# A change to a kernel

A Trainium2 kernel in raw Bass. Each change is traced through the code before it is run; then its result is given, and at the end why.

## The inputs

From the reference program:

~~~python
D_MODEL = 1024
BATCH = 1
SEQ = 512
DEPTH = 1
CHUNK = 64
HEAD_DIM = 64
D_A = 384
HEADS_A = D_A // HEAD_DIM
D_B = 256
HEADS_B = D_B // HEAD_DIM
D_C = 384
HEADS_C = D_C // HEAD_DIM
D_MIX = D_A + D_B + D_C
IN_COLS = 2 * D_A + 3 * D_B + 2 * D_C
CONV_A_WIDTH = 31
CONV_B_WIDTH = 3
SG_BLOCK = 128
PEER_HEADS = 8
D_KEY = 256
N_KEYS = 128
N_EXPERTS = N_KEYS * N_KEYS
TOPK = 16
PEER_BLOCK = 128
PLE_DIM = 256
EPS = 1e-6
D_MIX_2 = D_MODEL
SB_HEADS = 8
SB_HEAD_DIM = 64
SB_WIDTH = SB_HEADS * SB_HEAD_DIM
POOL_WINDOWS = (2, 4, 8, 16)
POOL_GROUPS = len(POOL_WINDOWS)
POOL_WIDTH = D_MIX_2 - SB_WIDTH
POOL_GROUP_DIM = POOL_WIDTH // POOL_GROUPS
IN_PROJ_COLS = 3 * SB_WIDTH + POOL_WIDTH
Q_BLOCK = 128
N_MEM = 256
MEM_HEADS = 4
MEM_HEAD_DIM = D_MODEL // MEM_HEADS
N_EXPERTS_2 = 32
TOP_K = 4
D_FF = D_MODEL
SWIGLU_LIMIT = 7.0
SWIGLU_ALPHA = 1.702
MOE_BLOCK = 128
RMS_EPS = 1e-5
_drawn_inputs = setup_inputs
def setup_inputs(seed=0):
    out = dict(first_inputs(seed))
    for name, value in second_inputs(seed + 1).items():
        if name != "x":
            out[name + "_2"] = value
    return out
def setup_inputs(seed=0):
    import zlib
    import numpy as np
    out = dict(_drawn_inputs(seed))
    spreads = {}
    factors = {'ln_c_b': 2.682,
     'g_mem_q_2': 2.695,
     'b_expert_in_2': 8.0,
     'b_expert_out_2': 8.0,
     'ln_a_b': 2.706,
     'g_ple': 2.695,
     'g_ffn': 3.083}
    for name, (base, spread) in spreads.items():
        noise = np.random.default_rng([zlib.crc32(name.encode()), seed]).standard_normal(out[name].shape)
        drawn = base * np.exp(spread * noise) if base else spread * noise
        out[name] = jnp.asarray(drawn.astype(out[name].dtype))
    for name, factor in factors.items():
        out[name] = (out[name] * factor).astype(out[name].dtype)
    return out
~~~

## The kernel

This version passes the check below. Parts that the changes do not touch are left out, as marked.

~~~python
from contextlib import ExitStack
import numpy as np
import concourse.bass as bass
from concourse import mybir
ALU = mybir.AluOpType
ACT = mybir.ActivationFunctionType
F32 = mybir.dt.float32
BF16 = mybir.dt.bfloat16
I32 = mybir.dt.int32
U32 = mybir.dt.uint32
AX = mybir.AxisListType.X
P = 128
S = 512
D = 1024
NT = S // P
KD = D // P
NC = 512
D_A, D_B, D_C = 384, 256, 384
TA, TB, TC = D_A // P, D_B // P, D_C // P
# ... lines 20 to 22 left out
HH = 16
PH = 8
NK = 128
TOPK = 16
# ... lines 27 to 30 left out
PADU = 16
# ... lines 32 to 34 left out
NE = 32
EK = 4
# ... lines 37 to 39 left out
NBP = 48
LEAST_LIVE = S * EK // P
GRP = 8
LOWEST = -3.0e38
# ... lines 44 to 50 stand in the diff
_Q = {}
_n = 0
for _name, _w in (("g_mix", KD), ("conv_a_w", TA * WA), ("conv_a_b", TA), ("ln_a_g", TA), ("ln_a_b", TA),
# ... lines 54 to 58 left out
def constants():
# ... lines 60 to 62 left out
    def put(name, a):
        o, w = _C[name]
        c[:, o:o + w] = a
    put("ident", p == m)
    put("lt", p < m)
    put("gt", p > m)
# ... lines 69 to 75 stand in the diff
    put("rcount", np.concatenate([1.0 / np.minimum(t + 1, w) for w in WINS])[None, :])
    put("eps", np.array([[EPS1, EPS2]]))
    return c
# ... lines 79 to 86 left out
def build(nc, t, out):
    ctx = ExitStack()
    with ctx:
        def sb(name, shape, dt=F32):
            return ctx.enter_context(nc.sbuf_tensor(name, shape, dt))
        def sem(name):
            return ctx.enter_context(nc.semaphore(name))
        wring = [sb(f"wring{i}", [P, KD * NC]) for i in range(4)]
        X = sb("work", [P, 4 * KD * NC])
        h = sb("h", [P, NT, D])
        aT = sb("aT", [P, KD, S])
        tok = sb("tok", [P, NT, D])
# ... lines 99 to 102 left out
        stat = sb("stat", [P, 64])
        bank = ctx.enter_context(nc.psum_tensor("banks", [P, 8, NC], F32))
        def const(name, lo=0, hi=None):
            o, w = _C[name]
            return cst[:, o + lo:o + (w if hi is None else hi)]
        def param(name, lo=0, hi=None):
            o, w = _Q[name]
# ... lines 110 to 116 stand in the diff
        act_done = sem("act_done")
        pool_done = sem("pool_done")
        first_in = sem("first_in")
        late_in = sem("late_in")
# ... lines 121 to 124 left out
        def steps(eng, labels):
            s = Steps(at[eng], labels)
            at[eng] = s.end()
            return s
        def cols(w, lo, n=NC, k=KD):
# ... lines 130 to 150 left out
        def dense(jobs, before_sp=None, after_dve=None):
            pe = steps("pe", range(len(jobs)))
            dv = steps("dve", [j for j, job in enumerate(jobs) if job[3] == "dve"])
            ac = steps("act", [j for j, job in enumerate(jobs) if job[3] == "act"])
# ... lines 155 to 161 left out
                def _(sp):
                    if before_sp:
                        before_sp(sp)
                    for c, j in last_of.items():
                        sp.wait_ge(pe_done, pe[j])
                        load_chunk(sp, c + 4)
                @block.tensor
                def _(eng):
                    seen = set()
                    for j, (c, mms, _, _, _, _) in enumerate(jobs):
                        if c not in seen:
                            wait_chunk(eng, c)
                            seen.add(c)
                        if j >= 8:
                            eng.wait_ge(*evacuated(j - 8))
                        for i, (dst, lhsT, rhs, start, stop) in enumerate(mms):
                            mm = nc.tensor.matmul(dst(j % 8), lhsT, rhs, start=start, stop=stop)
                        mm.then_inc(pe_done, 1)
# ... lines 180 to 188 left out
                def _(eng):
                    evacuate(eng, "dve", dv, dve_done)
                @block.scalar
                def _(eng):
                    evacuate(eng, "act", ac, act_done)
        def whole(n=NC, rows=P):
            return lambda b: bank[0:rows, b, 0:n]
        def t_job(c, col, src, n, who, evac, after=None, m=P):
# ... lines 197 to 200 left out
        def tok_job(c, col, n, src, tt, who, evac, after=None):
# ... lines 202 to 206 left out
        def normalise(src, ntt, eps_col, gain, dst, dstT, row=None, row_ap=None, sp_work=None):
            ac = steps("act", [("sq", i) for i in range(ntt)] + ["sd"] + [("out", k) for k in range(1, KD, 2)])
# ... lines 209 to 216 left out
                def _(sp):
                    if row_ap is not None:
                        sp.dma_start(grow[:, :], row_ap.to_broadcast([P, D])).then_inc(row_in, 16)
                    if sp_work:
                        sp_work(sp)
                @block.scalar
                def _(eng):
                    for i in range(ntt):
                        nc.scalar.activation(dst[:, i, :], src[:, i, :], ACT.Square,
                                             accum_out=ss[:, i:i + 1]).then_inc(act_done, 1)
                    eng.wait_ge(act_done, ac["sq", ntt - 1])
                    nc.scalar.activation(sd, ss, ACT.Sqrt, scale=1.0 / D,
                                         bias=const("eps", eps_col, eps_col + 1)).then_inc(act_done, 1)
                    for k in range(1, KD, 2):
                        eng.wait_ge(pe_done, pe[k])
                        g = 1.0 if gain is None else gain[:, k:k + 1]
                        nc.scalar.activation(dstT[:, k, 0:ntt * P], bank[:, k, 0:ntt * P], ACT.Copy,
                                             scale=g).then_inc(act_done, 1)
# ... lines 235 to 258 left out
                def _(eng):
                    for k in range(KD):
                        for i in range(ntt):
                            if k == 0:
                                eng.wait_ge(dve_done, dv["scale", i])
                            mm = nc.tensor.transpose(bank[:, k, i * P:(i + 1) * P], dst[:, i, k * P:(k + 1) * P], ident)
                        mm.then_inc(pe_done, 1)
        def final_norm(src, eps_col, row_ap, dst, junk, done_sp=None):
            ac = steps("act", [("sq", i) for i in range(NT)] + ["sd"])
# ... lines 268 to 273 left out
                def _(sp):
                    sp.dma_start(grow[:, :], row_ap.to_broadcast([P, D])).then_inc(row_in, 16)
                    if done_sp:
                        done_sp(sp, dv)
                @block.scalar
                def _(eng):
                    for i in range(NT):
                        nc.scalar.activation(junk[:, i, :], src[:, i, :], ACT.Square,
                                             accum_out=ss[:, i:i + 1]).then_inc(act_done, 1)
                    eng.wait_ge(act_done, ac["sq", NT - 1])
                    nc.scalar.activation(sd, ss, ACT.Sqrt, scale=1.0 / D,
                                         bias=const("eps", eps_col, eps_col + 1)).then_inc(act_done, 1)
                @block.vector
                def _(eng):
                    eng.wait_ge(act_done, ac["sd"])
                    nc.vector.reciprocal(rstd, sd).then_inc(dve_done, 1)
                    eng.wait_ge(dve_done, dv["rstd"])
                    eng.wait_ge(row_in, row_at)
                    for i in range(NT):
                        nc.vector.scalar_tensor_tensor(out=dst[:, i, :], in0=src[:, i, :], scalar=rstd[:, i:i + 1],
                                                       in1=grow[:, :], op0=ALU.mult, op1=ALU.mult).then_inc(dve_done, 1)
        def add_to_h(tt, lo, n=NC):
# ... lines 296 to 300 left out
        def region(lo, n):
            return X[:, lo:lo + n]
# ... lines 303 to 322 left out
        VAL, GATE, BG, CG, XB, U = 0, TA, 2 * TA, 2 * TA + TB, 2 * TA + 2 * TB, 2 * TA + 3 * TB
        with nc.Block() as block:
            @block.sync
            def _(sp):
                sp.dma_start(h[:, :, :], t["x"][0].rearrange("(t p) d -> p t d", p=P)).then_inc(first_in, 16)
                sp.dma_start(cst[:, :], t["consts"][:, :]).then_inc(first_in, 16)
                sp.dma_start(par[:, :], t["params"][:, :]).then_inc(first_in, 16)
                load_chunk(sp, 0)
                load_chunk(sp, 1)
                sp.dma_start(wsT[:, :, :], t["w_s_T"][:, :, :]).then_inc(late_in, 16)
                sp.dma_start(lnc[:, 0:D_C], t["ln_c_g"][0:1, :].to_broadcast([P, D_C])).then_inc(late_in, 16)
                sp.dma_start(lnc[:, D_C:2 * D_C], t["ln_c_b"][0:1, :].to_broadcast([P, D_C])).then_inc(late_in, 16)
                load_chunk(sp, 2)
                load_chunk(sp, 3)
                sp.wait_ge(first_in, 48)
# ... lines 338 to 347 left out
        VJ = 8 + NT - 1
        NJ = len(jobs)
# ... lines 350 to 353 left out
        def over(x, n):
            return x.rearrange("p (g o) -> p g o", o=1).to_broadcast([P, x.shape[1], n])
# ... lines 356 to 358 left out
        dv = steps("dve", [("pad", c) for c in range(TA)] + [("glu", c) for c in range(TA)]
                   + [x for k in range(WA) for x in V_LN.get(k, []) + [("tap", k, c) for c in range(TA)]]
                   + [("u1", i) for i in range(TC)] + [("u2", i) for i in range(TC)]
                   + [("am", c) for c in range(TA)] + [("ar", c) for c in range(TA)]
                   + [("as", c) for c in range(TA)])
        ac = steps("act", [x for j in range(NJ) for x in [("z", j)] + (["vsq"] if j == VJ + 1 else [])
# ... lines 365 to 367 left out
        po = steps("pool", ["ws", "pad"] + [("g", c) for c in range(TB)]
                   + [("t", k, c) for k in range(WB) for c in range(TB)]
                   + [("s", k, c) for k in range(1, WB) for c in range(TB)] + [("out", c) for c in range(TB)])
        with nc.Block() as block:
            @block.sync
            def _(sp):
                for c in range(5):
                    sp.wait_ge(pe_done, pe["z", max(j for j in range(NJ) if jobs[j][0] == c)])
                    load_chunk(sp, C_IN + c + 4)
# ... lines 377 to 468 left out
            def _(eng):
# ... lines 470 to 483 left out
                eng.wait_ge(act_done, ac["z", NJ - 1])
                eng.wait_ge(dve_done, dv["vb"])
                eng.wait_ge(pool_done, po["ws"])
# ... lines 487 to 498 left out
                for c in range(TA):
                    eng.wait_ge(act_done, ac["asq", c])
                    if c == 0:
                        eng.wait_ge(dve_done, dv["u1", TC - 1])
                        eng.wait_ge(dve_done, dv["am", TA - 1])
# ... lines 504 to 506 left out
            def _(eng):
                eng.wait_ge(late_in, mixer_at)
                eng.tensor_tensor(wsT[:, :, :], wsT[:, :, :],
                                  const("wsmask").rearrange("p (o i) -> p o i", o=1).to_broadcast([P, HC, P]),
                                  ALU.mult).then_inc(pool_done, 1)
                eng.memset(yb_in[:, :, 0:WB - 1], 0.0).then_inc(pool_done, 1)
                for c in range(TB):
                    eng.wait_ge(act_done, ac["z", made[XB + c]])
                    eng.tensor_tensor(yb_in[:, c, WB - 1:LB], zT[:, CG + c, :], zT[:, XB + c, :], ALU.mult).then_inc(pool_done, 1)
                eng.wait_ge(pool_done, po["g", TB - 1])
                dst = [zT[:, CG:CG + TB, :], zT[:, XB:XB + TB, :], yb_t]
                for k in range(WB):
                    for c in range(TB):
                        w = param("conv_b_w", c * WB + k, c * WB + k + 1)
                        eng.tensor_scalar(dst[k][:, c, :], yb_in[:, c, k:k + S], w, None, ALU.mult).then_inc(pool_done, 1)
                for k in range(1, WB):
                    for c in range(TB):
                        eng.wait_ge(pool_done, po["t", k, c] if k == 1 else po["s", k - 1, c])
                        if k > 1:
                            eng.wait_ge(pool_done, po["t", k, c])
                        eng.tensor_tensor(dst[0][:, c, :], dst[0][:, c, :], dst[k][:, c, :], ALU.add).then_inc(pool_done, 1)
                for c in range(TB):
# ... lines 529 to 545 stand in the diff
                for c in range(2):
                    sp.wait_ge(pe_done, pe["q", 4 * c + 3])
                    load_chunk(sp, C_Q + c + 4)
            @block.tensor
            def _(eng):
                eng.wait_ge(late_in, keys_at)
                for g in range(HH + 1):
                    if g < HH:
                        if g % 4 == 0:
                            wait_chunk(eng, C_Q + g // 4)
                        if g >= 4:
                            eng.wait_ge(act_done, ac["q", g - 4])
# ... lines 558 to 562 left out
                    if g:
                        s = g - 1
                        eng.wait_ge(act_done, ac["q", s])
# ... lines 566 to 572 left out
            def _(eng):
                for g in range(HH):
                    eng.wait_ge(pe_done, pe["q", g])
                    if g >= 4:
                        eng.wait_ge(pe_done, pe["s", g - 4])
                    nc.scalar.activation(qT[:, g % 4, :], bank[:, g % 4, :], ACT.Copy).then_inc(act_done, 1)
            @block.vector
            def _(eng):
                for g in range(HH):
# ... lines 582 to 593 stand in the diff
        cq = region(o + 1024, 2 * PH * TOPK).bitcast(U32)
        cf = region(o + 1280, 2 * PH * TOPK)
        ef = region(o + 1536, 2 * PH * TOPK)
        sm = region(o + 1792, 2 * PH)
        ce = region(o + 1808, PH * TOPK).rearrange("p (h k) -> p h k", h=PH)
        GK = PH * TOPK
        gates = sb("gates", [P, (NT + 1) * GK])
        eidx = sb("eidx", [P, (NT + 1) * GK], I32)
        top = sem("top_steps")
# ... lines 603 to 605 left out
        def top_program():
            prog = []
            def step(need, f):
# ... lines 609 to 625 stand in the diff
        c4 = cand.rearrange("p h (i j) -> p h i j", i=TOPK)
        for hd in range(PH):
            s = step(last, lambda hd=hd: nc.vector.tensor_tensor(
                c4[:, hd], kv4[:, hd, 0, :].rearrange("p (i o) -> p i o", o=1).to_broadcast([P, TOPK, TOPK]),
                kv4[:, hd, 1, :].rearrange("p (o j) -> p o j", o=1).to_broadcast([P, TOPK, TOPK]), ALU.add))
# ... lines 631 to 640 left out
        for half in range(2):
# ... lines 642 to 645 left out
            for hd in range(PH):
                s5 = step(s4, lambda half=half, hd=hd: nc.vector.tensor_tensor(
                    hot4[:, hd], hot4[:, hd],
                    kf4[:, hd, half, :].rearrange("p (o i) -> p o i", o=1).to_broadcast([P, TOPK, TOPK]), ALU.mult))
            s6 = step(s5, lambda half=half: nc.vector.tensor_reduce(ef[:, half * GK:(half + 1) * GK], hot3, AX, ALU.add))
        IDX = step(s6, None)
        SUB = step(lastc, lambda: nc.vector.tensor_tensor(
            ce, cv, cv[:, :, 0:1].to_broadcast([P, PH, TOPK]), ALU.subtract))
        s7 = step(SUB, lambda: nc.vector.tensor_reduce(sm[:, 0:PH], ce, AX, ALU.add))
# ... lines 655 to 662 stand in the diff
                    eng.wait_ge(top, need - (need > SUB))
                if n + 1 == first:
                    ins = nc.vector.tensor_copy(SW, X[:, bass.ds(tile * (HH * NK), HH * NK)]
                                                .rearrange("p (g k) -> p g k", g=HH))
# ... lines 667 to 676 left out
                ins.then_inc(differ if n + 1 == SUB else top, 1)
            eng.wait_ge(top, NSTEP - 1)
            eng.sem_clear(top)
            eng.sem_inc(picked, 1)
        def exponentials(eng, tile):
            eng.wait_ge(differ, tile + 1)
            nc.scalar.activation(ce, ce, ACT.Exp).then_inc(exps, 1)
# ... lines 684 to 690 stand in the diff
        slot = [wring[C_PE % 4 + j // 4][:, j % 4 * D:(j % 4 + 1) * D] for j in range(GRP)]
        assert (C_PG % 4, (C_PG + 1) % 4, C_PE % 4) == (3, 0, 1) and GRP == 8
        work = aT[:, :, :].rearrange("p k s -> p (k s)")
# ... lines 694 to 726 left out
        with nc.Block() as block:
            @block.gpsimd
            def _(eng):
                def gather(rows, tt, g, side, v):
                    ix = cur[:, side * GRP:(side + 1) * GRP]
                    eng.tensor_copy(ix, eidx[:, bass.ds(tt * GK + g * GRP, GRP)]).then_inc(cur_ready, 1)
                    eng.wait_ge(cur_ready, turn(tt, g, v) + 1)
                    eng.sem_inc(pool_turn, 1)
                    for j in range(GRP):
                        eng.wait_ge(slot_used[j], turn(tt, g, v) + 1)
                        eng.sem_inc(pool_turn, 1)
                        eng.indirect_dma_start(slot[j], None, rows, bass.IndirectOffsetOnAxis(ap=ix[:, j:j + 1], axis=0))\
                           .then_inc(row_in_slot[j], 16)
                with eng.Fori(0, NT) as tt:
                    eng.wait_ge(picked, tt + 1)
                    eng.sem_inc(pool_turn, 1)
# ... lines 743 to 820 left out
                        mm = nc.tensor.matmul(bank[:, n, :], const("zero"), tok[:, 0, n * NC:(n + 1) * NC],
                                              start=True, stop=False, skip_group_check=True)
# ... lines 823 to 849 left out
        dv = steps("dve", range(NT))
        with nc.Block() as block:
            @block.vector
            def _(eng):
                for tt in range(NT):
                    nc.vector.tensor_tensor(h[:, tt, :], h[:, tt, :], gsb[:, tt, :], ALU.add).then_inc(dve_done, 1)
# ... lines 856 to 887 left out
        ZBANK, ABANK, OBANK, GBANK = 0, 3, 6, 7
# ... lines 889 to 900 left out
        dvl = [("z", 0), ("sp", 0), ("mask", 0, 0), ("mask", 0, 1)]
# ... lines 902 to 916 left out
        dv = steps("dve", dvl + ["srec"] + [("sn", k) for k in range(4)])
        ac = steps("act", acl + [("sq", 3), "ssd"])
# ... lines 919 to 922 left out
        po = steps("pool", ["upad"] + pool_labels)
        with nc.Block() as block:
            @block.sync
            def _(sp):
                sp.dma_start(wpool, t["w_pool_2"][0].rearrange("g c e -> c g e")).then_inc(row_in, 16)
                for i in range(LEAST_LIVE, NBP, NT):
                    sp.dma_start(y_dram[i * P:(i + NT) * P, :].rearrange("(t p) d -> p t d", p=P), h[:, :, :])\
                      .then_inc(rows_filled, 16)
                sp.wait_ge(rows_filled, 16 * (NBP - LEAST_LIVE) // NT)
            @block.gpsimd
            def _(eng):
                eng.memset(uT[:, :, 0:PADU], 0.0).then_inc(pool_done, 1)
                prev = po["upad"]
                for g, win in enumerate(WINS):
                    src = uT[:, g, :]
                    step_ = 1
                    for i in range(nsum[g]):
                        dst = pl[i % 2]
                        lo = 2 * step_ - 1
# ... lines 942 to 945 left out
                        src = dst
                        step_ *= 2
                    dst = pooled[g]
# ... lines 949 to 956 left out
            def _(eng):
# ... lines 958 to 965 left out
                def sums_of(hd):
# ... lines 967 to 969 left out
                    for i in range(4):
                        for j in range(i, 4):
                            dst = zpart(ABANK, i)[:, (j - i) * P:]
# ... lines 973 to 987 left out
                        mm = nc.tensor.matmul(bank[:, b, :], const("ones"), sqs[k], start=k % 4 == 0, stop=k % 4 == 3)
# ... lines 989 to 1010 left out
            def _(eng):
# ... lines 1012 to 1028 left out
                def deviation(n, b, name):
# ... lines 1030 to 1032 left out
                    dst = v2[:, 0, :] if n == 0 else qk[:, 0, :]
# ... lines 1034 to 1120 left out
            def _(sp):
                sp.dma_start(mem[:, :, :], t["mem_2"][0].rearrange("(t p) d -> p t d", p=P)).then_inc(late_in, 16)
                sp.wait_ge(late_in, mem_at)
# ... lines 1124 to 1144 left out
        dv = steps("dve", [x for u in range(8) for x in (("max", u), ("neg", u))] + ["rec"]
                   + [("p", u) for u in range(8)] + [("t", k) for k in range(0, 8, 2)] + [("o", c) for c in range(0, 8, 2)])
        ac = steps("act", [("e", u, j) for u in range(8) for j in range(2)]
                   + [("t", k) for k in range(1, 8, 2)] + [("o", c) for c in range(1, 8, 2)])
        with nc.Block() as block:
# ... lines 1150 to 1180 left out
            def _(eng):
# ... lines 1182 to 1191 left out
                for u, (tt, half) in enumerate(units):
                    pr = prob[:, tt, 2 * half:2 * half + 2, :]
                    nc.vector.tensor_tensor(pr, pr, over(ri[:, 2 * u:2 * u + 2], NMEM), ALU.mult).then_inc(dve_done, 1)
# ... lines 1195 to 1201 left out
            def _(eng):
                for u, (tt, half) in enumerate(units):
                    eng.wait_ge(dve_done, dv["neg", u])
                    for j in range(2):
                        nc.scalar.activation(prob[:, tt, 2 * half + j, :], bank[:, u, j * NMEM:(j + 1) * NMEM], ACT.Exp,
                                             scale=SCALE, bias=nmx[:, 2 * u + j:2 * u + j + 1],
                                             accum_out=rs[:, 2 * u + j:2 * u + j + 1]).then_inc(act_done, 1)
                for k in range(1, 8, 2):
                    eng.wait_ge(pe_done, pe["t", k // TM, k % TM])
                    nc.scalar.activation(pTt[:, k // TM, k % TM, :], bank[:, k, :], ACT.Copy).then_inc(act_done, 1)
                for c in range(1, 8, 2):
                    eng.wait_ge(pe_done, pe["o", c])
                    nc.scalar.activation(mixT[:, c, :], bank[:, c, :], ACT.Copy).then_inc(act_done, 1)
# ... lines 1215 to 1223 left out
        r_at = at["late"]
        def router_loads(sp):
            sp.dma_start(wr[:, :, :], t["w_router_2"][0].rearrange("(k p) e -> p k e", p=P)).then_inc(late_in, 16)
            sp.dma_start(br[:, :], t["b_router_2"][0:1, :].to_broadcast([P, NE])).then_inc(late_in, 16)
            for i in range(3):
                sp.dma_start(bexp[i * NE:(i + 1) * NE, :], t["b_expert"][:, :]).then_inc(late_in, 16)
        normalise(h, NT, 1, None, tok, aT, row=grow, row_ap=t["g_ffn_2"][0:1, :], sp_work=router_loads)
        lg = region(o, NT * NE).rearrange("p (t e) -> p t e", t=NT)
        o += NT * NE
        tv = region(o, NT * 8).rearrange("p (t k) -> p t k", t=NT)
# ... lines 1234 to 1236 left out
        tf = region(o, NT * 8).rearrange("p (t k) -> p t k", t=NT)
        o += NT * 8
        oh = region(o, NT * EK * NE).rearrange("p (t k e) -> p t k e", t=NT, k=EK)
        o += NT * EK * NE
        oh2 = region(o, NT * EK * NE).rearrange("p (t k e) -> p t k e", t=NT, k=EK)
        o += NT * EK * NE
        M = region(o, NT * NE).rearrange("p (t e) -> p t e", t=NT)
        o += NT * NE
        R = region(o, NT * NE)
        o += NT * NE
        q4 = region(o, NT * NE)
# ... lines 1248 to 1259 stand in the diff
        o += NE
        bst = region(o, NE)
        o += NE
        cmpb = region(o, NBP * NE).rearrange("p (b e) -> p b e", b=NBP)
        o += NBP * NE
        bh = region(o, 3 * D // 2).bitcast(BF16)[0:3 * NE, :]
# ... lines 1266 to 1291 stand in the diff
        o = 2 * KD * NC
        xg = region(o, D)
        gsb_ = region(o + D, D)
# ... lines 1295 to 1323 left out
        def load_w1(sp, e, c):
            sp.dma_start(w1s[c], we1[bass.ds(e, 1), :, GU[c]:GU[c] + NC]
                         .rearrange("o (k p) n -> p (o k) n", p=P)).then_inc(w1_in[c], 16)
# ... lines 1327 to 1346 stand in the diff
                eng.wait_ge(late_in, r_at)
                for tt in range(NT):
                    for k in range(KD):
                        mm = nc.tensor.matmul(bank[:, 0, tt * NE:(tt + 1) * NE], aT[:, k, tt * P:(tt + 1) * P], wr[:, k, :],
# ... lines 1351 to 1363 stand in the diff
                eng.wait_ge(dve_done, dv["tsub"])
                nc.scalar.activation(tv[:, :, EK:2 * EK], tv[:, :, EK:2 * EK], ACT.Exp).then_inc(act_done, 1)
            @block.vector
            def _(eng):
                eng.wait_ge(late_in, r_at)
                eng.wait_ge(pe_done, pe["lg"])
                nc.vector.tensor_tensor(lg, bank[:, 0, 0:NT * NE].rearrange("p (t e) -> p t e", t=NT),
                                        over_t(br[:, :]), ALU.add).then_inc(dve_done, 1)
                eng.wait_ge(dve_done, dv["lg"])
                for i in range(NT):
                    nc.vector.max(tv[:, i, :], lg[:, i, :]).then_inc(dve_done, 1)
                for i in range(NT):
                    eng.wait_ge(dve_done, dv["mx", i])
# ... lines 1377 to 1391 stand in the diff
                eng.wait_ge(dve_done, dv["oh", NT - 1])
                nc.vector.tensor_reduce(M, oh.rearrange("p t k e -> p t e k"), AX, ALU.add).then_inc(dve_done, 1)
                eng.wait_ge(pe_done, pe["cnt"])
                cnt = bank[:, 2, 0:NE]
                nc.vector.tensor_scalar(nb, cnt, 0.0, None, ALU.is_gt).then_inc(dve_done, 1)
                prev, a, b = "nb0", nb, nb2
                for j in range(1, 4):
# ... lines 1399 to 1401 left out
                    prev, a, b = f"nb{j}", b, a
                eng.wait_ge(dve_done, dv["nb3"])
                nc.vector.tensor_tensor_scan(out=bend, data0=const("ones", 0, NE), data1=a, initial=0.0,
                                             op0=ALU.mult, op1=ALU.add).then_inc(dve_done, 1)
                eng.wait_ge(dve_done, dv["bend"])
# ... lines 1407 to 1419 stand in the diff
                eng.wait_ge(dve_done, dv["q1"])
                nc.vector.tensor_scalar(tq, R, float(2 * P), None, ALU.is_ge).then_inc(dve_done, 1)
                eng.wait_ge(dve_done, dv["q2"])
                nc.vector.tensor_tensor(q4, q4, tq, ALU.add).then_inc(dve_done, 1)
                eng.wait_ge(dve_done, dv["q2a"])
                nc.vector.tensor_scalar(tq, R, float(3 * P), None, ALU.is_ge).then_inc(dve_done, 1)
                eng.wait_ge(dve_done, dv["q3"])
                nc.vector.tensor_tensor(q4, q4, tq, ALU.add).then_inc(dve_done, 1)
                eng.wait_ge(dve_done, dv["q3a"])
                nc.vector.scalar_tensor_tensor(out=R, in0=q4, scalar=float(-P), in1=R, op0=ALU.mult, op1=ALU.add)\
                  .then_inc(dve_done, 1)
# ... lines 1431 to 1472 stand in the diff
                with eng.If(b + ahead < n):
                    body(b)
                with eng.Else():
                    eng.nop()
            return n
        with nc.Block() as block:
# ... lines 1479 to 1493 left out
            def _(eng):
                def gather(col, turn):
                    eng.tensor_copy(curs, slots[:, col]).then_inc(curs_ready, 1)
                    eng.wait_ge(curs_ready, turn)
                    eng.sem_inc(pool_turn, 1)
# ... lines 1499 to 1501 left out
                def body(b):
                    eng.wait_ge(x_t, b * 2 + 2)
                    eng.sem_inc(pool_turn, 1)
# ... lines 1505 to 1585 left out
            def _(eng):
# ... lines 1587 to 1589 left out
                    nc.vector.tensor_scalar(ohb, cst[0:3 * NE, _C["emod"][0]:_C["emod"][0] + P],
                                            blkf[0:3 * NE, col], None, ALU.is_equal).then_inc(oh_ready, 1)
# ... lines 1592 to 1596 left out
                def body(b):
                    for half in range(2):
                        lo, hi = half * NC, (half + 1) * NC
# ... lines 1600 to 1618 left out
        dv = steps("dve", [(k, tt) for k in range(EK) for tt in range(NT)])
        with nc.Block() as block:
            @block.gpsimd
            def _(eng):
                for n in range(NT * EK):
                    k, tt = n // NT, n % NT
                    if n >= 8:
                        eng.wait_ge(dve_done, dv[(n - 8) // NT, (n - 8) % NT])
                    eng.indirect_dma_start(got[n % 8], None, y_dram,
                                           bass.IndirectOffsetOnAxis(ap=srow[:, tt * EK + k:tt * EK + k + 1], axis=0))\
                       .then_inc(got_in[n % 8], 16)
            @block.vector
            def _(eng):
                for n in range(NT * EK):
                    k, tt = n // NT, n % NT
                    eng.wait_ge(got_in[n % 8], 16 * (n // 8 + 1))
                    if k:
                        eng.wait_ge(dve_done, dv[k - 1, tt])
                    nc.vector.scalar_tensor_tensor(out=h[:, tt, :], in0=got[n % 8], scalar=gk[:, tt * EK + k:tt * EK + k + 1],
                                                   in1=h[:, tt, :], op0=ALU.mult, op1=ALU.add).then_inc(dve_done, 1)
# ... lines 1639 to 1681 left out
~~~

## The check

Each version is built for the chip and then run in the instruction-level simulator with its race detector on. The run must end, and the outputs must be finite and agree with the reference within bounds. A version can fail by a data race, a semaphore race, a deadlock, NaN or inf, wrong values, a read of memory that it has not written, or a refusal by the build. The simulator fills memory that was never written with NaN and refuses most reads of bytes that still belong to an earlier tile. The race detector takes semaphore waits and drains, with what follows from them, as order. Queue order serves between TensorE's matmuls and transposes, except in the row-tile case below; on another engine it does not order a compute instruction's write after an earlier compute instruction's read, whatever the distance. It also counts as data races, when nothing orders them, two engines on one PSUM bank and 32-partition quadrant, reads included; two matmuls from different row tiles of one tiling mode into one bank and quadrant; and two Pool instructions in which different Q7 cores both read or both write the same 16 partitions, the cores being counted from each operand's start partition. A wait on an engine's compute instruction covers its earlier compute instructions. Most reads of SBUF or PSUM bytes last written under another tensor's name are refused, padding included.

## Change 1, to the kernel above

~~~diff
--- before.py
+++ after.py
@@ -44,7 +44,7 @@
 _C = {}
 _n = 0
 for _name, _w in (("ident", P), ("lt", P), ("gt", P), ("ones", P), ("bones", P), ("wsmask", P),
-                  ("iota", NBP), ("tok", NT), ("emod", P), ("rcount", 4 * PADU), ("zero", P), ("eps", 2)):
+                  ("iota", P), ("tok", NT), ("emod", P), ("rcount", 4 * PADU), ("zero", P), ("eps", 2)):
     _C[_name] = (_n, _w)
     _n += _w
 NCONST = _n
@@ -69,7 +69,7 @@
     put("ones", 1.0)
     put("bones", (p // HD == m // HD) / HD)
     put("wsmask", p // HD <= m // HD)
-    put("iota", np.arange(NBP)[None, :])
+    put("iota", m)
     put("tok", p + P * np.arange(NT)[None, :])
     put("emod", p % NE + 0 * m)
     t = np.arange(PADU)
@@ -110,7 +110,6 @@
             return par[:, o + lo:o + (w if hi is None else hi)]
         ident = const("ident")
         xn_dram = nc.dram_tensor("ffn_rows", (S, D), F32).ap()
-        tokmap_dram = nc.dram_tensor("slot_tokens", (P * NBP, 1), I32).ap()
         y_dram = nc.dram_tensor("expert_rows", (NBP * P, D), F32).ap()
         pe_done = sem("pe_done")
         dve_done = sem("dve_done")
@@ -529,17 +528,27 @@
                     eng.wait_ge(pool_done, po["s", WB - 1, c])
                     eng.tensor_tensor(mixT[:, TA + c, :], dst[0][:, c, :], zT[:, BG + c, :], ALU.mult).then_inc(pool_done, 1)
         project_into_h(C_OUT, mixT)
-        SC0 = 0
         scores = region(0, NT * HH * NK).rearrange("p (t g k) -> p t g k", t=NT, g=HH)
-        qT = region(8192, 4 * S).rearrange("p (c s) -> p c s", c=4)
+        qT = region(12288, 4 * S).rearrange("p (c s) -> p c s", c=4)
         keysT = region(10240, HH * NK).rearrange("p (g k) -> p g k", g=HH)
         at["late"] += 16
         keys_at = at["late"]
         normalise(h, NT, 0, None, tok, aT, row=grow, row_ap=t["g_ffn"][0:1, :],
                   sp_work=lambda sp: sp.dma_start(keysT[:, :, :], t["sub_keys_T"][:, :, :]).then_inc(late_in, 16))
+        SW = region(NT * HH * NK, HH * NK).rearrange("p (g k) -> p g k", g=HH)
+        o = 14336
+        kv = region(o, HH * TOPK).rearrange("p (g k) -> p g k", g=HH)
+        ki = region(o + 256, HH * TOPK).bitcast(U32).rearrange("p (g k) -> p g k", g=HH)
+        def best_steps(src, v, i):
+            return [lambda: nc.vector.max(v[:, 0:8], src),
+                    lambda: nc.vector.max_index(i[:, 0:8], v[:, 0:8], src),
+                    lambda: nc.vector.match_replace(src, v[:, 0:8], src, LOWEST),
+                    lambda: nc.vector.max(v[:, 8:16], src),
+                    lambda: nc.vector.max_index(i[:, 8:16], v[:, 8:16], src)]
+        NBEST = 5
         pe = steps("pe", [x for g in range(HH + 1) for x in ([("q", g)] if g < HH else []) + ([("s", g - 1)] if g else [])])
         ac = steps("act", [("q", g) for g in range(HH)])
-        dv = steps("dve", [("s", g) for g in range(HH)])
+        dv = steps("dve", [x for g in range(HH) for x in [("s", g), ("sw", g)] + [("best", g, i) for i in range(NBEST)]])
         with nc.Block() as block:
             @block.sync
             def _(sp):
@@ -582,12 +591,14 @@
                     eng.wait_ge(pe_done, pe["s", g])
                     nc.vector.tensor_copy(scores[:, :, g, :], bank[:, 4 + g % 4, :].rearrange("p (t k) -> p t k", t=NT))\
                       .then_inc(dve_done, 1)
-        SW = region(NT * HH * NK, HH * NK).rearrange("p (g k) -> p g k", g=HH)
+                    eng.wait_ge(dve_done, dv["s", g])
+                    nc.vector.tensor_copy(SW[:, g, :], scores[:, 0, g, :]).then_inc(dve_done, 1)
+                    for i, f in enumerate(best_steps(SW[:, g, :], kv[:, g, :], ki[:, g, :])):
+                        eng.wait_ge(dve_done, dv["best", g, i - 1] if i else dv["sw", g])
+                        f().then_inc(dve_done, 1)
         cand = region(10240, PH * TOPK * TOPK).rearrange("p (h c) -> p h c", h=PH)
         hot = region(12288, PH * TOPK * TOPK)
         o = 14336
-        kv = region(o, HH * TOPK).rearrange("p (g k) -> p g k", g=HH)
-        ki = region(o + 256, HH * TOPK).bitcast(U32).rearrange("p (g k) -> p g k", g=HH)
         kf = region(o + 512, HH * TOPK).rearrange("p (g k) -> p g k", g=HH)
         cv = region(o + 768, PH * TOPK).rearrange("p (h k) -> p h k", h=PH)
         ci = region(o + 896, PH * TOPK).bitcast(U32)
@@ -609,17 +620,16 @@
                 prog.append((need, f))
                 return len(prog)
             def best(src, v, i, pre):
-                a = step(pre, lambda: nc.vector.max(v[:, 0:8], src))
-                b = step(a, lambda: nc.vector.max_index(i[:, 0:8], v[:, 0:8], src))
-                c = step(b, lambda: nc.vector.match_replace(src, v[:, 0:8], src, LOWEST))
-                d = step(c, lambda: nc.vector.max(v[:, 8:16], src))
-                return step(d, lambda: nc.vector.max_index(i[:, 8:16], v[:, 8:16], src))
+                for f in best_steps(src, v, i):
+                    pre = step(pre, f)
+                return pre
             return prog, step, best
         prog, step, best = top_program()
         first = step(0, None)
         last = first
         for g in range(HH):
             last = best(SW[:, g, :], kv[:, g, :], ki[:, g, :], first)
+        HALVES = last
         a = step(last, lambda: nc.vector.tensor_copy(kf, ki))
         kv4 = kv.rearrange("p (h two) k -> p h two k", two=2)
         kf4 = kf.rearrange("p (h two) k -> p h two k", two=2)
@@ -655,8 +665,12 @@
         s8 = step(s7, lambda: nc.vector.reciprocal(sm[:, PH:2 * PH], sm[:, 0:PH]))
         GAT = step(s8, None)
         NSTEP = len(prog)
-        def pick_best(eng, tile):
+        def pick_best(eng, tile, done=0):
+            if done:
+                eng.sem_inc(top, done)
             for n, (need, f) in enumerate(prog):
+                if n < done:
+                    continue
                 if n + 1 == s7:
                     eng.wait_ge(exps, tile + 1)
                 elif need:
@@ -684,7 +698,7 @@
         with nc.Block() as block:
             @block.vector
             def _(eng):
-                pick_best(eng, 0)
+                pick_best(eng, 0, done=HALVES)
             @block.scalar
             def _(eng):
                 exponentials(eng, 0)
@@ -1248,12 +1262,13 @@
         o += NT * NE
         tq = region(o, NT * NE)
         o += NT * NE
-        am = region(o, NT * NE)
-        o += NT * NE
-        ay = region(o, NT * NE)
-        o += NT * NE
+        rowhot = region(o, NT * EK * P).rearrange("p (c r) -> p c r", c=NT * EK)
+        o += NT * EK * P
+        blkhot = region(o, NT * EK * NBP).rearrange("p (c b) -> p c b", c=NT * EK)
+        o += NT * EK * NBP
         nb = region(o, NE)
         o += NE
+        gsum = stat[:, 32:32 + 2 * NT]
         nb2 = region(o, NE)
         o += NE
         bend = region(o, NE)
@@ -1266,26 +1281,22 @@
         o += 3 * D // 2
         assert o <= 4 * KD * NC
         gk = sb("gk", [P, NT * EK])
-        smap = sb("smap", [P, NT * EK], I32)
         srow = sb("srow", [P, NT * EK], I32)
         blkf = sb("blkf", [P, NBP])
         blki = sb("blki", [P, NBP], I32)
         live = sb("live", [P, 1], I32)
-        tki = sb("tki", [P, NT], I32)
         slots = sb("slots", [P, NBP], I32)
         b3 = sb("b3", [3 * NE, 3 * D], BF16)
-        zero_i = slots
-        def bc(x, shape):
-            return x.to_broadcast(shape)
         dvl = ["lg"] + [("mx", i) for i in range(NT)] + [("ix", i) for i in range(NT)] + ["tf", "tsub"]
-        dvl += ["esum", "erec", "gk"] + [("oh", i) for i in range(NT)] + ["M"]
+        dvl += [("oh", i) for i in range(NT)] + ["M"]
         dvl += ["nb0", "nb1", "nb2", "nb3", "bend", "bst", "live", "cmp", "blkf", "blkm", "blki"]
-        dvl += ["R", "q1", "q2", "q2a", "q3", "q3a", "p", "bq", "am", "ay"]
-        dvl += ["selm", "fmap", "smap", "sely", "frow", "srow", "tki", "zero"]
-        dvl += ["hi", "r1", "mid", "r2", "lo", "midc"]
+        dvl += ["R", "q1", "q2", "q2a", "q3", "q3a", "p", "bq"]
+        dvl += ["selr", "row", "rowhot", "selq", "blk", "blkeq", "blkhot", "frow", "srow"]
+        dvl += ["esum", "erec", "gk", "slots"]
         dv = steps("dve", dvl)
         ac = steps("act", ["exp"])
-        pe = steps("pe", ["lg", "rank", "cnt"])
+        pe = steps("pe", ["lg", "cnt", "rank", "slots"])
+        po = steps("pool", ["hi", "r1", "mid", "r2", "lo", "midc"])
         ws = [wring[i][:, :] for i in range(4)] + [region(0, KD * NC), region(KD * NC, KD * NC)]
         w1s = [w.rearrange("p (k n) -> p k n", k=KD) for w in ws[0:4]]
         w2s = [w.rearrange("p (k n) -> p k n", k=4) for w in ws[4:6]]
@@ -1327,20 +1338,15 @@
         def load_w2(sp, e, c):
             sp.dma_start(w2s[c], we2[bass.ds(e, 1), c * NC:(c + 1) * NC, :]
                          .rearrange("o (k p) n -> p (o k) n", p=P)).then_inc(w2_in[c], 16)
-        map_zero, map_set, rows_out, map_in = sem("map_zero"), sem("map_set"), sem("rows_out"), sem("map_in")
+        rows_out = sem("rows_out")
         with nc.Block() as block:
             @block.sync
             def _(sp):
                 sp.dma_start(xn_dram.rearrange("(t p) d -> p t d", p=P), tok[:, :, :]).then_inc(rows_out, 16)
-                sp.wait_ge(dve_done, dv["zero"])
-                sp.dma_start(tokmap_dram.rearrange("(p b) o -> p (b o)", p=P), zero_i[:, :]).then_inc(map_zero, 16)
                 sp.wait_ge(dve_done, dv["blki"])
                 e = sp.value_load(blki[0:1, 0:1], min_val=0, max_val=NE - 1)
                 for c in range(4):
                     load_w1(sp, e, c)
-                sp.wait_ge(map_set, 16 * NT * EK)
-                sp.dma_start(slots[:, :], tokmap_dram.rearrange("(p b) o -> p (b o)", p=P)).then_inc(map_in, 16)
-                sp.wait_ge(map_in, 16)
                 sp.wait_ge(rows_out, 16)
             @block.tensor
             def _(eng):
@@ -1351,13 +1357,18 @@
                                               start=k == 0, stop=k == KD - 1)
                 mm.then_inc(pe_done, 1)
                 eng.wait_ge(dve_done, dv["M"])
+                for j in range(NT):
+                    mm = nc.tensor.matmul(bank[:, 2, 0:NE], const("ones"), M[:, j, :], start=j == 0, stop=j == NT - 1)
+                mm.then_inc(pe_done, 1)
                 for tt in range(NT):
                     for j in range(tt + 1):
                         mm = nc.tensor.matmul(bank[:, 1, tt * NE:(tt + 1) * NE], const("lt") if j == tt else const("ones"),
                                               M[:, j, :], start=j == 0, stop=j == tt)
                 mm.then_inc(pe_done, 1)
-                for j in range(NT):
-                    mm = nc.tensor.matmul(bank[:, 2, 0:NE], const("ones"), M[:, j, :], start=j == 0, stop=j == NT - 1)
+                eng.wait_ge(dve_done, dv["blkhot"])
+                for c in range(NT * EK):
+                    mm = nc.tensor.matmul(bank[:, 3, 0:NBP], rowhot[:, c, :], blkhot[:, c, :], start=c == 0,
+                                          stop=c == NT * EK - 1)
                 mm.then_inc(pe_done, 1)
             @block.scalar
             def _(eng):
@@ -1377,15 +1388,9 @@
                     nc.vector.max_index(ti[:, i, :], tv[:, i, :], lg[:, i, :]).then_inc(dve_done, 1)
                 eng.wait_ge(dve_done, dv["ix", NT - 1])
                 nc.vector.tensor_copy(tf, ti).then_inc(dve_done, 1)
-                nc.vector.tensor_tensor(tv[:, :, EK:2 * EK], tv[:, :, 0:EK], bc(tv[:, :, 0:1], [P, NT, EK]), ALU.subtract)\
+                nc.vector.tensor_tensor(tv[:, :, EK:2 * EK], tv[:, :, 0:EK], tv[:, :, 0:1].to_broadcast([P, NT, EK]), ALU.subtract)\
                   .then_inc(dve_done, 1)
-                eng.wait_ge(act_done, ac["exp"])
-                nc.vector.tensor_reduce(nb[:, 0:NT], tv[:, :, EK:2 * EK], AX, ALU.add).then_inc(dve_done, 1)
-                eng.wait_ge(dve_done, dv["esum"])
-                nc.vector.reciprocal(nb[:, 4:4 + NT], nb[:, 0:NT]).then_inc(dve_done, 1)
-                eng.wait_ge(dve_done, dv["erec"])
-                nc.vector.tensor_tensor(gk[:, :].rearrange("p (t k) -> p t k", t=NT), tv[:, :, EK:2 * EK],
-                                        over(nb[:, 4:4 + NT], EK), ALU.mult).then_inc(dve_done, 1)
+                eng.wait_ge(dve_done, dv["tf"])
                 for i in range(NT):
                     nc.vector.tensor_tensor(oh[:, i, :, :], over(tf[:, i, 0:EK], NE),
                                             over_t(const("iota", 0, NE)), ALU.is_equal).then_inc(dve_done, 1)
@@ -1407,13 +1412,14 @@
                 nc.vector.tensor_tensor(bst, bend, a, ALU.subtract).then_inc(dve_done, 1)
                 nc.vector.tensor_copy(live[:, :], bend[:, NE - 1:NE]).then_inc(dve_done, 1)
                 nc.vector.tensor_tensor(cmpb, bend.rearrange("p (o e) -> p o e", o=1).to_broadcast([P, NBP, NE]),
-                                        over(const("iota"), NE), ALU.is_le).then_inc(dve_done, 1)
+                                        over(const("iota", 0, NBP), NE), ALU.is_le).then_inc(dve_done, 1)
                 eng.wait_ge(dve_done, dv["cmp"])
                 nc.vector.tensor_reduce(blkf[:, :], cmpb, AX, ALU.add).then_inc(dve_done, 1)
                 eng.wait_ge(dve_done, dv["blkf"])
                 nc.vector.tensor_scalar(blkf[:, :], blkf[:, :], float(NE - 1), None, ALU.min).then_inc(dve_done, 1)
                 eng.wait_ge(dve_done, dv["blkm"])
                 nc.vector.tensor_copy(blki[:, :], blkf[:, :]).then_inc(dve_done, 1)
+                eng.wait_ge(pe_done, pe["rank"])
                 nc.vector.tensor_copy(R, bank[:, 1, 0:NT * NE]).then_inc(dve_done, 1)
                 eng.wait_ge(dve_done, dv["R"])
                 nc.vector.tensor_scalar(q4, R, float(P), None, ALU.is_ge).then_inc(dve_done, 1)
@@ -1431,42 +1437,49 @@
                 nc.vector.tensor_tensor(q4.rearrange("p (t e) -> p t e", t=NT), q4.rearrange("p (t e) -> p t e", t=NT),
                                         over_t(bst), ALU.add).then_inc(dve_done, 1)
                 eng.wait_ge(dve_done, dv["bq"])
-                nc.vector.scalar_tensor_tensor(out=am, in0=R, scalar=float(NBP), in1=q4, op0=ALU.mult, op1=ALU.add)\
-                  .then_inc(dve_done, 1)
-                nc.vector.scalar_tensor_tensor(out=ay, in0=q4, scalar=float(P), in1=R, op0=ALU.mult, op1=ALU.add)\
-                  .then_inc(dve_done, 1)
-                eng.wait_ge(dve_done, dv["ay"])
-                for src, dst, n, (l1, l2) in ((am, smap, 0, ("selm", "fmap")), (ay, srow, 1, ("sely", "frow"))):
+                rsel, qsel, frow = stat[:, 0:16], stat[:, 16:32], stat[:, 40:56]
+                for src, dst, l1, l2 in ((R, rsel, "selr", "row"), (q4, qsel, "selq", "blk")):
                     s3 = src.rearrange("p (t o e) -> p t o e", t=NT, o=1).to_broadcast([P, NT, EK, NE])
-                    if n:
-                        eng.wait_ge(dve_done, dv["fmap"])
                     nc.vector.tensor_tensor(oh2, oh, s3, ALU.mult).then_inc(dve_done, 1)
                     eng.wait_ge(dve_done, dv[l1])
-                    f = stat[:, n * 16:(n + 1) * 16]
-                    nc.vector.tensor_reduce(f, oh2.rearrange("p t k e -> p (t k) e"), AX, ALU.add).then_inc(dve_done, 1)
+                    nc.vector.tensor_reduce(dst, oh2.rearrange("p t k e -> p (t k) e"), AX, ALU.add).then_inc(dve_done, 1)
                     eng.wait_ge(dve_done, dv[l2])
-                    nc.vector.tensor_copy(dst[:, :], f).then_inc(dve_done, 1)
-                nc.vector.tensor_copy(tki[:, :], const("tok")).then_inc(dve_done, 1)
-                nc.vector.memset(zero_i[:, :], 0).then_inc(dve_done, 1)
+                    if l2 == "row":
+                        nc.vector.tensor_tensor(rowhot, const("iota").rearrange("p (o r) -> p o r", o=1)
+                                                .to_broadcast([P, NT * EK, P]), over(dst, P), ALU.is_equal).then_inc(dve_done, 1)
+                    else:
+                        nc.vector.tensor_tensor(blkhot, const("iota", 0, NBP).rearrange("p (o r) -> p o r", o=1)
+                                                .to_broadcast([P, NT * EK, NBP]), over(dst, NBP), ALU.is_equal).then_inc(dve_done, 1)
+                eng.wait_ge(dve_done, dv["blkeq"])
+                bh4 = blkhot.rearrange("p (t k) b -> p t (k b)", t=NT)
+                nc.vector.tensor_tensor(bh4, bh4, over(const("tok"), EK * NBP), ALU.mult).then_inc(dve_done, 1)
+                nc.vector.scalar_tensor_tensor(out=frow, in0=qsel, scalar=float(P), in1=rsel, op0=ALU.mult, op1=ALU.add)\
+                  .then_inc(dve_done, 1)
+                eng.wait_ge(dve_done, dv["frow"])
+                nc.vector.tensor_copy(srow[:, :], frow).then_inc(dve_done, 1)
+                eng.wait_ge(act_done, ac["exp"])
+                nc.vector.tensor_reduce(gsum[:, 0:NT], tv[:, :, EK:2 * EK], AX, ALU.add).then_inc(dve_done, 1)
+                eng.wait_ge(dve_done, dv["esum"])
+                nc.vector.reciprocal(gsum[:, NT:2 * NT], gsum[:, 0:NT]).then_inc(dve_done, 1)
+                eng.wait_ge(dve_done, dv["erec"])
+                nc.vector.tensor_tensor(gk[:, :].rearrange("p (t k) -> p t k", t=NT), tv[:, :, EK:2 * EK],
+                                        over(gsum[:, NT:2 * NT], EK), ALU.mult).then_inc(dve_done, 1)
+                eng.wait_ge(pe_done, pe["slots"])
+                nc.vector.tensor_copy(slots[:, :], bank[:, 3, 0:NBP]).then_inc(dve_done, 1)
+            @block.gpsimd
+            def _(eng):
                 B = bexp
-                nc.vector.tensor_copy(b3[:, :], B).then_inc(dve_done, 1)
-                eng.wait_ge(dve_done, dv["hi"])
-                nc.vector.tensor_tensor(B, B, b3[:, :], ALU.subtract).then_inc(dve_done, 1)
-                eng.wait_ge(dve_done, dv["r1"])
-                nc.vector.tensor_copy(bh, B).then_inc(dve_done, 1)
-                eng.wait_ge(dve_done, dv["mid"])
-                nc.vector.tensor_tensor(B, B, bh, ALU.subtract).then_inc(dve_done, 1)
-                eng.wait_ge(dve_done, dv["r2"])
-                nc.vector.tensor_copy(b3[2 * NE:3 * NE, :], B[2 * NE:3 * NE, :]).then_inc(dve_done, 1)
-                nc.vector.tensor_copy(b3[NE:2 * NE, :], bh[NE:2 * NE, :]).then_inc(dve_done, 1)
-            @block.gpsimd
-            def _(eng):
-                eng.wait_ge(map_zero, 16)
-                eng.wait_ge(dve_done, dv["zero"])
-                for j in range(NT * EK):
-                    eng.indirect_dma_start(tokmap_dram, bass.IndirectOffsetOnAxis(ap=smap[:, j:j + 1], axis=0),
-                                           tki[:, j // EK:j // EK + 1], None).then_inc(map_set, 16)
-                eng.wait_ge(map_set, 16 * NT * EK)
+                eng.wait_ge(late_in, r_at)
+                eng.tensor_copy(b3[:, :], B).then_inc(pool_done, 1)
+                eng.wait_ge(pool_done, po["hi"])
+                eng.tensor_tensor(B, B, b3[:, :], ALU.subtract).then_inc(pool_done, 1)
+                eng.wait_ge(pool_done, po["r1"])
+                eng.tensor_copy(bh, B).then_inc(pool_done, 1)
+                eng.wait_ge(pool_done, po["mid"])
+                eng.tensor_tensor(B, B, bh, ALU.subtract).then_inc(pool_done, 1)
+                eng.wait_ge(pool_done, po["r2"])
+                eng.tensor_copy(b3[2 * NE:3 * NE, :], B[2 * NE:3 * NE, :]).then_inc(pool_done, 1)
+                eng.tensor_copy(b3[NE:2 * NE, :], bh[NE:2 * NE, :]).then_inc(pool_done, 1)
         def each_block(eng, body, ahead=0):
             n = eng.value_load(live[0:1, 0:1], min_val=1, max_val=NBLK)
             with eng.Fori(0, NBLK - ahead) as b:
~~~

### Trace

**Step 1. Hunks in order.**
- Constants: `iota` widens from NBP=48 to P=128 columns and is filled with `m`.
- `tokmap_dram` goes.
- Product-key block: `qT` moves to X columns 12288; `SW`, `kv`, `ki` and `best_steps` are defined earlier; DVE labels become `s`, `sw` and five `best` per g.
- The Q loop copies tile 0 into `SW` and selects the top 16 there.
- `best` reuses `best_steps`; `HALVES` is recorded; `pick_best` takes `done`, and tile 0 passes HALVES.
- Router: `am`/`ay` give way to `rowhot`/`blkhot`; `gsum` uses `stat`; `smap`, `tki` go.
- The DRAM slot map and its three semaphores give way to a matmul into bank 3.
- PE order becomes lg, cnt, rank, slots.
- The bias split moves from DVE to Pool under `pool_done`.

**Step 2. `iota`.** `put("tok", p + P * np.arange(NT)[None, :])` makes `p` a column, and `put("emod", p % NE + 0 * m)` spans P columns, so `m` is the row 0..127. The printed old full-width use is now `const("iota", 0, NBP)`, and the NE use was already sliced. Uses in lines 642 to 645 are left out; that one-hot is 16 wide, so a bare 48-wide operand would not have fitted before. SBUF grows by 320 bytes per partition, less 64 for `smap` and 16 for `tki`. The total cannot be formed from the printed lines.

**Step 3. X layout in the Q block.** `scores` is 4·16·128 = 8192 columns, 0 to 8192. `SW` is 8192 to 10240, `keysT` 10240 to 12288, `qT` 12288 to 14336, `kv` 14336 to 14592, `ki` 14592 to 14848. X has 16384. The old `qT` sat on `SW`, which would have been a race; the move removes it. `cand` on `keysT` and `hot` on `qT` belong to later blocks.

**Step 4. DVE loop by hand.** The labels per g are seven, and the code increments s, sw and five steps: seven. For g=0 the copy from bank 4 increments s; `wait_ge(dve_done, dv["s", g])` guards the `SW` copy; `best` 0 waits on `sw`, and `best` i waits on i−1. `match_replace` rewrites `SW[:, 0, :]` only after `max_index` has finished reading. The second `max` waits on the replacement. g=7 and g=15 repeat this in their own 128 columns and 16 outputs.

Could the longer loop deadlock PE? Lines 558 to 562 are left out, but DVE publishes `s` for g before its local work and waits there only on PE and on its own past increments. PE's wait through `dv["s", ...]` follows the new labels. No cycle is visible.

**Step 5. `pick_best(eng, 0, done=HALVES)`.** `first` is step 1 and sixteen calls add 80, so HALVES = 81. `eng.sem_inc(top, 81)` stands in for exactly 81 increments, all before SUB, so `need - (need > SUB)` stays aligned. The first executed step has need 81 and is met by that increment alone. Later steps add one each, and the ending wait for NSTEP−1 still matches.

Does the increment falsely claim that `kv` has landed? Its writers ran in the earlier `nc.Block()`. The passing version crossed this same boundary from the DVE write of `scores` to the DVE `SW` copy, whose need was 0 and which had no wait. That read would have been a reported race unless the block end orders it. Tiles 1 to 3 use done=0, unchanged.

The lambdas inside `best_steps` bind that call's parameters, so later calls do not disturb them.

**Step 6. Router scratch.** From `lg` to `bh`: 128, three of 32 (taking `ti` as one), 512, 512, four of 128, 2048, 768, four of 32, 1536, 1536, which is 7776 columns. The start `o` lies in omitted lines. A start up to 8608 fits the assert; whether it holds cannot be decided here.

**Step 7. Router front.** `oh` used to follow `gk`; it now follows `eng.wait_ge(dve_done, dv["tf"])`, which orders the read of `tf`. ACT exponentiates `tv[:, :, EK:2 * EK]` after `tsub`, and DVE next reads it after `wait_ge(act_done, ac["exp"])`. No DVE write to `tv` comes between.

**Step 8. PE order and banks.** PE writes bank 2 (cnt), then bank 1 (rank). DVE reads bank 2 after `pe["cnt"]` while PE may still write bank 1. The Trainium skill's PSUM page makes a collision a matter of one bank and quadrant, so separate banks are safe. Does DVE read bank 1 early, since rank now follows cnt? The new `eng.wait_ge(pe_done, pe["rank"])` before the `R` copy closes that. Bank 3 is written only by the sixteen slots matmuls and read after `pe["slots"]`. Its first matmul has `start=c == 0`, which gives the fresh start the PSUM page asks for.

**Step 9. Slot arithmetic.** `R` holds the row within its block and `q4` the block, both finished at `bq`. Pass one writes `oh2`, reduces to `stat[:, 0:16]`, waits on `row`, and builds `rowhot` [P,16,128]. Pass two rewrites `oh2`; the `row` wait already covers its reader. It reduces to columns 16 to 32, waits on `blk`, and builds `blkhot`. After `blkeq`, the view [P,4,192] is multiplied by `tok`, whose tile index matches c = 4t+k.

PE waits on `blkhot`, which comes after `rowhot` on DVE. Output [r, b] sums over tokens the product of row match and id in block b. Each slot has at most one token, so the result is that id, at most 511, or 0 when empty. The old map at R·48+q4, read back as (p b), held the same. All 128 rows and 48 columns are written, so `slots` has no hole.

**Step 10. Label counts.** After bq: selr, row, rowhot, selq, blk, blkeq, blkhot, frow, srow, esum, erec, gk, slots. The instructions come in that order, one increment each. `gsum` is stat 32 to 40 and `frow` 40 to 56: disjoint and inside 64. `frow` reads `qsel` and `rsel` after their waits; `srow` waits on `frow`.

**Step 11. Pool bias split.** `late_in` at `r_at` was the same wait that DVE relied on. Six instructions match six labels. All operands are SBUF. The GPSIMD page warns that consecutive Pool instructions are no barrier between cores. `b3[2 * NE:3 * NE]` starts at partition 64 and is counted on cores 0 and 1, while `hi` wrote those partitions with cores 4 and 5. The wait on `r2` precedes `lo` and covers hi, r1 and mid. `midc` works on partitions 32 to 63, disjoint from `lo`'s 64 to 95, and `bh` was finished by `mid`. Could `load_w1` overwrite `bexp`? The old split also ran after `blki`, unordered with those loads, so an overlap would have been a race in a version that passes.

**Step 12. Removed synchronisation.** SP no longer waits on `zero` or the map; the printed waits on map semaphores go with their increments. `slots` is now written by DVE and read by Pool in the next block, across the boundary of step 5. The `xn_dram` write still ends in `wait_ge(rows_out, 16)`.

**Step 13. Weighing.** No fault was found. The residual risk is the X assert, the SBUF total and removed names in unseen lines. The riskiest new access is Pool's offset-partition rewrite of `b3`, closed by `eng.wait_ge(pool_done, po["r2"])`; next is DVE's bank 1 read, closed by the `rank` wait. The forecast is a pass.

Verdict before the run: it passes the check (chance of passing: 84 in 100).

### Result

The version passed the check.

## Why change 1 passed

A near version failed with a data race:

~~~text
RaceCondition: Single-core race (core 0)
READ(work) without proper synchronization with prior op WRITE(work) which is DVE instruction #1688, but this READ is only synchronized with DVE instructions through #1687.
Prior Instruction I-5112 : DVE TensorCopy wait:S[dve_done]>=476 out=[dt.float32@work_set+3552:[[16384, 128], [1, 32]]] in=[dt.uint32@work_set+3520:[[16384, 128], [1, 32]]]  update:S[dve_done]++1
Current Instruction I-5114 : DVE TensorTensor out=[dt.float32@work_set+3584:[[16384, 128], [1, 128]]] in=[dt.float32@work_set+3552:[[16384, 128], [1, 4], [0, 32]], dt.float32@cst_set+768:[[1222, 128], [0, 4], [1, 32]]] op=AluOpType.is_equal  update:S[dve_done]++1
~~~

From that version to this one:

~~~diff
--- before.py
+++ after.py
@@ -1391,4 +1391,5 @@
                 nc.vector.tensor_tensor(tv[:, :, EK:2 * EK], tv[:, :, 0:EK], tv[:, :, 0:1].to_broadcast([P, NT, EK]), ALU.subtract)\
                   .then_inc(dve_done, 1)
+                eng.wait_ge(dve_done, dv["tf"])
                 for i in range(NT):
                     nc.vector.tensor_tensor(oh[:, i, :, :], over(tf[:, i, 0:EK], NE),
@@ -1419,4 +1420,5 @@
                 eng.wait_ge(dve_done, dv["blkm"])
                 nc.vector.tensor_copy(blki[:, :], blkf[:, :]).then_inc(dve_done, 1)
+                eng.wait_ge(pe_done, pe["rank"])
                 nc.vector.tensor_copy(R, bank[:, 1, 0:NT * NE]).then_inc(dve_done, 1)
                 eng.wait_ge(dve_done, dv["R"])
~~~

The near version lacked both waits. The operands match its message to the code: the uint32 copy into `work_set+3552` is `nc.vector.tensor_copy(tf, ti)`, and the reader is the first `oh` comparison against `iota`. Only the `tsub` instruction stands between them, and nothing waited on `tf`. The first added line, `eng.wait_ge(dve_done, dv["tf"])`, gives that order.

Before the change, `oh` came after `gk`, whose `wait_ge(dve_done, dv["erec"])` counted past `tf`. Moving the gate arithmetic to the end removed that cover.

The deciding rule, from the message and the Trainium skill's VectorE page: program order and the DRAIN do not make a same-engine read-after-write safe; a semaphore wait does.

The second line, `eng.wait_ge(pe_done, pe["rank"])`, guards bank 1. The old PE order put `cnt` after `rank`, so the wait on `pe["cnt"]` covered both. Now `cnt` comes first and the DVE read of `bank[:, 1, 0:NT * NE]` needs its own wait. The near run stopped at the first race, so a race on bank 1 there is likely but not run.

The rest holds: `sem_inc(top, done)` supplies the 81 skipped counts, bank 3 is read after `pe["slots"]`, and the Pool split waits on `r2` before its offset-partition writes.

On a chip. No chip run of this version is shown, and a pass in the simulator leaves that open.

The trace in hindsight. Step 7 decided it: it names `eng.wait_ge(dve_done, dv["tf"])` as ordering the read of `tf`, the pair in the message. Step 8 closes bank 1 with the `rank` wait.

Step 6's total of 7776 recounts. Its open start is settled by the message: `tf` at 3552 puts `lg` at 3360, so the end is 11136, under 16384. The pass also settles step 2's SBUF total and step 13's doubt over removed names.

Steps 2 and 4 touch left-out lines (642 to 645, 558 to 562). Step 5 infers the order across the block end, and step 11 the absence of overlap with `bexp`, from the earlier version's pass.

To carry over. When a change moves instructions later or swaps two matmul groups, check which reads relied on the waits that moved with them: a DVE read of a just-written DVE result, and a wait on the group that used to be last.
